# A change to a kernel

A Trainium2 kernel in Tile for eight cores. Each change is traced through the code before it is run; then its result is given, and at the end why.

## The reference

~~~python
import math
import jax, jax.numpy as jnp
from jax import lax
import numpy as np
D_MODEL = 2048
BATCH = 1
SEQ = 512
DEPTH = 1
EPS = 1e-6
MLA_HEADS = 8
QK_NOPE_DIM = 128
QK_ROPE_DIM = 64
V_HEAD_DIM = 128
QK_HEAD_DIM = QK_NOPE_DIM + QK_ROPE_DIM
Q_LORA_RANK = 512
KV_LORA_RANK = 512
MLA_WIDTH = MLA_HEADS * V_HEAD_DIM
CONV_GROUPS = 8
CONV_GROUP_DIM = 128
CONV_WIDTH = CONV_GROUPS * CONV_GROUP_DIM
MIX_WIDTH = MLA_WIDTH + CONV_WIDTH
CONV_KERNEL = 3
ROPE_THETA = 10000.0
Q_BLOCK = 128
IN_SPLITS = (Q_LORA_RANK, KV_LORA_RANK, QK_ROPE_DIM, CONV_WIDTH, CONV_WIDTH, CONV_WIDTH)
IN_WIDTH = sum(IN_SPLITS)
D_FF = 5632
kernel_name = "hymba_mla_shortconv_convffn_encoder_block"
def rmsnorm(x, g):
    xf = x.astype(jnp.float32)
    y = xf * lax.rsqrt(jnp.mean(xf * xf, axis=-1, keepdims=True) + EPS)
    return (y * g.astype(jnp.float32)).astype(x.dtype)
def conv3_centred(h, w):
    hp = jnp.pad(h, ((0, 0), (1, 1), (0, 0)))
    return hp[:, :-2] * w[0] + hp[:, 1:-1] * w[1] + hp[:, 2:] * w[2]
def rope_tables(seq, dim, dtype):
    pos = jnp.arange(seq, dtype=jnp.float32)
    inv_freq = 1.0 / (ROPE_THETA ** (jnp.arange(0, dim, 2, dtype=jnp.float32) / dim))
    ang = pos[:, None] * inv_freq[None, :]
    return jnp.cos(ang).astype(dtype), jnp.sin(ang).astype(dtype)
def apply_rope(x, cos, sin):
    half = x.shape[-1] // 2
    x1, x2 = x[..., :half], x[..., half:]
    c = cos[None, :, None, :]
    s = sin[None, :, None, :]
    return jnp.concatenate([x1 * c - x2 * s, x1 * s + x2 * c], axis=-1)
def dense_bidirectional_attention(q, k, v):
    b, s, h, dqk = q.shape
    dv = v.shape[-1]
    nb = s // Q_BLOCK
    scale = 1.0 / math.sqrt(dqk)
    qb = q.reshape(b, nb, Q_BLOCK, h, dqk).transpose(1, 0, 2, 3, 4)
    def one_block(q_blk):
        scores = jnp.einsum('bqhd,bkhd->bhqk', q_blk, k).astype(jnp.float32) * scale
        probs = jax.nn.softmax(scores, axis=-1).astype(v.dtype)
        return jnp.einsum('bhqk,bkhd->bqhd', probs, v)
    out = lax.map(one_block, qb)
    return out.transpose(1, 0, 2, 3, 4).reshape(b, s, h, dv)
def setup_float32(seed: int = 0) -> dict:
    key = jax.random.key(0)
    ks = jax.random.split(key, 20)
    f32 = jnp.float32
    def w(k, shape, fan_in):
        return jax.random.normal(k, shape, f32) * (fan_in ** -0.5)
    def gain(k, shape):
        return 1.0 + 0.02 * jax.random.normal(k, shape, f32)
    L = DEPTH
    return {
        "x": jax.random.normal(ks[0], (BATCH, SEQ, D_MODEL), f32),
        "attn_norm_g": gain(ks[1], (L, D_MODEL)),
        "w_in": w(ks[2], (L, D_MODEL, IN_WIDTH), D_MODEL),
        "q_a_norm_g": gain(ks[3], (L, Q_LORA_RANK)),
        "kv_a_norm_g": gain(ks[4], (L, KV_LORA_RANK)),
        "w_q_b": w(ks[5], (L, Q_LORA_RANK, MLA_HEADS * QK_HEAD_DIM), Q_LORA_RANK),
        "w_kv_b": w(ks[6], (L, KV_LORA_RANK, MLA_HEADS * (QK_NOPE_DIM + V_HEAD_DIM)), KV_LORA_RANK),
        "sc_conv_w": w(ks[7], (L, CONV_KERNEL, CONV_WIDTH), CONV_KERNEL),
        "out_norm_attn_g": gain(ks[8], (L, MLA_WIDTH)),
        "out_norm_conv_g": gain(ks[9], (L, CONV_WIDTH)),
        "w_o": w(ks[10], (L, MIX_WIDTH, D_MODEL), MIX_WIDTH),
        "ffn_norm_g": gain(ks[11], (L, D_MODEL)),
        "w_ffn_up": w(ks[12], (L, D_MODEL, 2 * D_FF), D_MODEL),
        "ffn_conv_w": w(ks[13], (L, CONV_KERNEL, 2 * D_FF), CONV_KERNEL),
        "ffn_conv_b": 0.01 * jax.random.normal(ks[14], (L, 2 * D_FF), f32),
        "w_ffn_down": w(ks[15], (L, D_FF, D_MODEL), D_FF),
        "final_norm_g": gain(ks[16], (D_MODEL,)),
    }
def reference_float32(x, attn_norm_g, w_in, q_a_norm_g, kv_a_norm_g, w_q_b, w_kv_b,
              sc_conv_w, out_norm_attn_g, out_norm_conv_g, w_o, ffn_norm_g,
              w_ffn_up, ffn_conv_w, ffn_conv_b, w_ffn_down, final_norm_g):
    b, s, _ = x.shape
    cos, sin = rope_tables(s, QK_ROPE_DIM, x.dtype)
    split_points = list(np.cumsum(IN_SPLITS)[:-1])
    for l in range(DEPTH):
        h = rmsnorm(x, attn_norm_g[l])
        z = h @ w_in[l]
        c_q, c_kv, k_rope, gate_b, gate_c, sc_h = jnp.split(z, split_points, axis=-1)
        q = (rmsnorm(c_q, q_a_norm_g[l]) @ w_q_b[l]).reshape(b, s, MLA_HEADS, QK_HEAD_DIM)
        q = jnp.concatenate([q[..., :QK_NOPE_DIM], apply_rope(q[..., QK_NOPE_DIM:], cos, sin)], axis=-1)
        kv = (rmsnorm(c_kv, kv_a_norm_g[l]) @ w_kv_b[l]).reshape(b, s, MLA_HEADS, QK_NOPE_DIM + V_HEAD_DIM)
        k_nope, v = kv[..., :QK_NOPE_DIM], kv[..., QK_NOPE_DIM:]
        k_pe = apply_rope(k_rope[:, :, None, :], cos, sin)
        k = jnp.concatenate([k_nope, jnp.broadcast_to(k_pe, (b, s, MLA_HEADS, QK_ROPE_DIM))], axis=-1)
        attn = dense_bidirectional_attention(q, k, v).reshape(b, s, MLA_WIDTH)
        y_conv = gate_b * conv3_centred(gate_c * sc_h, sc_conv_w[l])
        merged = jnp.concatenate([rmsnorm(attn, out_norm_attn_g[l]),
                                  rmsnorm(y_conv, out_norm_conv_g[l])], axis=-1)
        x = x + merged @ w_o[l]
        h = rmsnorm(x, ffn_norm_g[l])
        u = conv3_centred(h @ w_ffn_up[l], ffn_conv_w[l]) + ffn_conv_b[l]
        g, val = u[..., :D_FF], u[..., D_FF:]
        x = x + (jax.nn.silu(g) * val) @ w_ffn_down[l]
    return rmsnorm(x, final_norm_g)
_first_inputs = setup_float32
def setup_float32(seed=0):
    import zlib
    import numpy as np
    out = dict(_first_inputs(seed))
    spreads = {}
    factors = {'q_a_norm_g': 5.785,
     'kv_a_norm_g': 3.702,
     'out_norm_attn_g': 5.523,
     'out_norm_conv_g': 5.283,
     'ffn_norm_g': 5.075,
     'ffn_conv_b': 8.0,
     'final_norm_g': 2.907}
    for name, (base, spread) in spreads.items():
        noise = np.random.default_rng([zlib.crc32(name.encode()), seed]).standard_normal(out[name].shape)
        drawn = base * np.exp(spread * noise) if base else spread * noise
        out[name] = __import__('jax').numpy.asarray(drawn.astype(out[name].dtype))
    for name, factor in factors.items():
        out[name] = (out[name] * factor).astype(out[name].dtype)
    return out
_narrow_inputs = setup_float32
def setup_float32(seed=0):
    out = dict(_narrow_inputs(seed))
    wider = {'out_norm_attn_g': 3.41, 'out_norm_conv_g': 3.41, 'ffn_conv_b': 3.01, 'final_norm_g': 3.26}
    for name, times in wider.items():
        mean = out[name].mean()
        out[name] = (mean + times * (out[name] - mean)).astype(out[name].dtype)
    return out
_drawn_inputs = setup_float32
def setup_float32(seed=0):
    import zlib
    import numpy as np
    out = dict(_drawn_inputs(seed))
    spreads = {}
    factors = {}
    for name, (base, spread) in spreads.items():
        noise = np.random.default_rng([zlib.crc32(name.encode()), seed]).standard_normal(out[name].shape)
        drawn = base * np.exp(spread * noise) if base else spread * noise
        out[name] = __import__('jax').numpy.asarray(drawn.astype(out[name].dtype))
    for name, factor in factors.items():
        out[name] = (out[name] * factor).astype(out[name].dtype)
    return out
def setup_inputs():
    return {k: jnp.asarray(v).astype(jnp.bfloat16) for k, v in setup_float32(0).items()}
def reference(**inputs):
    out = reference_float32(**{k: v.astype(jnp.float32) for k, v in inputs.items()})
    return jax.tree.map(lambda v: v.astype(jnp.bfloat16), out)
~~~

## The kernel

This version passes the check below. Parts that the changes do not touch are left out, as marked.

~~~python
import math
import ml_dtypes
import numpy as np
from concourse import bass, mybir
BF = mybir.dt.bfloat16
F32 = mybir.dt.float32
HF = mybir.dt.float16
ACTF = mybir.ActivationFunctionType
OP = mybir.AluOpType
AX = mybir.AxisListType
PE = mybir.EngineType.PE
SP = mybir.EngineType.SP
EPS = 1e-6
S8 = ("core_a", "core_b", "hbm")
GROUPS = [list(range(8))]
NT = 4
# ... lines 17 to 29 left out
def _tables():
    pos = np.arange(512, dtype=np.float32)
# ... lines 32 to 34 left out
    rope = np.concatenate([cos, cos, -sin, sin], axis=0)
    eye = np.eye(128, dtype=np.float32)
    dup = np.zeros((128, 128), np.float32)
    for k in range(128):
        dup[k, k % 64] = 1.0
        dup[k, k % 64 + 64] = 1.0
    return np.concatenate([eye, dup], axis=1).astype(ml_dtypes.bfloat16), rope.astype(np.float16)
def kernel(tc, ins, outs):
    nc = tc.nc
    out = outs[0]
    V, A, G, T = nc.vector, nc.scalar, nc.gpsimd, nc.tensor
    x = ins["x"]
    w_in = ins["w_in"]
    def dep(later, earlier):
        tc.add_manual_dep(
            later.ins,
            earlier.ins.name,
            mybir.DependencyInfo(mybir.DependencyClass.Sync, mybir.DependencyReason.DATA),
            reason="load order",
        )
    from contextlib import ExitStack
# ... lines 56 to 62 stand in the diff
            return ps.tile(shape, dt, name=name, tag="small", bufs=2)
        tabb = cp.tile([128, 256], BF, name="tabb")
        eye = tabb[:, 0:128]
        dup = tabb[:, 128:256]
        ropet = cp.tile([128, 512], HF, name="ropet")
        rope = ropet[:]
        onesb = cp.tile([128, 128], BF, name="onesb")
# ... lines 70 to 79 stand in the diff
        uv = [cp.tile([128, 16, c], BF, name=f"uv{i}") for i, c in enumerate(UC)]
        wd = cp.tile([128, 5, 8, 256], BF, name="wd")
        wdh = cp.tile([128, 4, 256], BF, name="wdh")
        gfin = cp.tile([128, 256], BF, name="gfin")
        r3 = [cp.tile([128, 8, 516], BF, name=f"r3{h}") for h in range(2)]
        x2 = cp.tile([128, NT, 256], F32, name="x2")
        r2b = cp.tile([128, 512], F32, name="r2b")
        p1 = tc.sbuf_pool(name="p1", bufs=1)
        q1 = p1.__enter__()
        xT = [q1.tile([128, 8, 512], BF, name=f"xT{i}") for i in range(2)]
        rC = q1.tile([128, 8, 66], BF, name="rC")
        xra = q1.tile([64, 8, 256], BF, name="xra")
        xr = q1.tile([128, NT, 256], BF, name="xr")
        xo2 = q1.tile([64, 2048], BF, name="xo2")
        wg = [q1.tile([128, 16, 128], BF, name=f"wg{i}") for i in range(2)]
        wq = q1.tile([128, 4, 256], BF, name="wq")
        wkv = q1.tile([128, 4, 256], BF, name="wkv")
        payx = [q1.tile([128, 512], BF, name=f"payx{i}") for i in range(2)]
        payc = q1.tile([128, 66], BF, name="payc")
        pay1 = q1.tile([128, 512], HF, name="pay1")
        r1 = q1.tile([128, 8, 512], HF, name="r1")
        pays = q1.tile([128, 8], BF, name="pays")
        rs = q1.tile([128, 8, 8], BF, name="rs")
        payk = q1.tile([128, 64], HF, name="payk")
        rk = q1.tile([128, 8, 64], HF, name="rk")
        payy = [q1.tile([128, 260], BF, name=f"payy{h}") for h in range(2)]
        ry = [q1.tile([128, 8, 260], BF, name=f"ry{h}") for h in range(2)]
        payo = [q1.tile([128, 260], BF, name=f"payo{h}") for h in range(2)]
        ro = [q1.tile([128, 8, 260], BF, name=f"ro{h}") for h in range(2)]
        pay3 = [q1.tile([128, 516], BF, name=f"pay3{h}") for h in range(2)]
        rx2 = q1.tile([128, 512], F32, name="rx2")
        rx4 = q1.tile([128, NT], F32, name="rx4")
        gcol = q1.tile([128, 1], F32, name="gcol")
        ropeo = q1.tile([128, 64], F32, name="ropeo")
        roperx = q1.tile([128, 64], F32, name="roperx")
        csq = q1.tile([128, 512], BF, name="csq", tag="csq")
        qa_ = q1
        xo = qa_.tile([128, 1024], BF, name="xo", tag="xo")
        wc = qa_.tile([128, 16, 128], BF, name="wc", tag="wc")
        wkr = qa_.tile([128, 16, 128], BF, name="wkr", tag="wkr")
        sqj = qa_.tile([128, 1024], BF, name="sqj", tag="sqj")
        tab_np, rope_np = _tables()
        tab_d = nc.inline_tensor(tab_np, name="tabs")
        rope_d = nc.inline_tensor(rope_np, name="ropes")
        for h in range(2):
            nc.sync.dma_start(out=xo[64 * h:64 * h + 64, :], in_=x[0, :, h * 1024:(h + 1) * 1024])
        A.dma_start(out=tabb[:], in_=tab_d[:, :])
        A.dma_start(out=garow[:], in_=ins["attn_norm_g"][0].rearrange("(k p) -> k p", p=128))
        spid = nc.sync.partition_id()
        gpid = nc.gpsimd.partition_id()
        def win(off):
            return w_in[0, :, bass.ds(spid * 128 + off, 128)].rearrange("(k p) c -> p k c", p=128)
# ... lines 132 to 142 stand in the diff
        cc = es.enter_context(ExitStack())
        c1 = cc.enter_context(tc.collective(replica_groups=GROUPS, shared_outs=[b[:] for b in shared], sems=13))
        def hilo(dst, src, n):
            V.tensor_copy(dst[:, 0:n], src)
            return V.tensor_tensor(dst[:, n:2 * n], src, dst[:, 0:n], OP.subtract)
        def sumr(dst, rcv, n):
            V.tensor_reduce(dst, rcv.rearrange("p r (s t) -> p t r s", s=2), AX.XY, OP.add)
        def bcast(coll, i, dst, src, pat):
            inc = coll.remote_dma_broadcast_einops(dst[:], src[:], remote_sem=coll.sems[i], repeat=pat)
            coll.wait_inc(coll.sems[i], inc, acquire=[dst[:]])
            return coll.last_trigger
        P2 = "R p f -> S p R f"
        def rsqrt(dst, src):
            G.tensor_tensor(dst, src, mhalf[0:src.shape[0], 0:src.shape[-1]], OP.pow)
        def bc(name, r, dst, pool):
            hl = pool.tile([128, 2 * NT], BF, name=f"hl_{name}")
            hilo(hl[:], r, NT)
            for t in range(NT):
                for s in range(2):
                    T.matmul(dst[:, t * 128:(t + 1) * 128], hl[:, s * NT + t:s * NT + t + 1].to_broadcast([128, 128]), eye,
                             start=(s == 0), stop=(s == 1))
        pg = small("pg", [128, 16], BF)
# ... lines 165 to 178 left out
        ssx = q1.tile([128, 1], F32, name="ssx")
        A.activation(sqj[:], xo[:], ACTF.Square, accum_out=ssx[:])
        sxh = q1.tile([128, 2], BF, name="sxh")
        hilo(sxh[:], ssx[:], 1)
        pss = small("pss", [128, 1])
        for s in range(2):
            T.matmul(pss[:], dup, sxh[:, s:s + 1], start=(s == 0), stop=(s == 1))
        mse = q1.tile([128, 1], F32, name="mse")
        V.tensor_scalar(mse[:], pss[:], 1.0 / 2048, EPS, OP.mult, OP.add)
        rxo = q1.tile([128, 1], F32, name="rxo")
        rsqrt(rxo[:], mse[:])
        V.tensor_copy(payc[:, 64:65], rxo[:])
        V.tensor_copy(payc[:, 65:66], rxo[:])
        prx = small("prx", [128, 64])
        T.matmul(prx[:], payc[0:64, 64:65].to_broadcast([64, 128]), eye[0:64, 0:64], start=True, stop=True)
        lastx = V.tensor_copy(payc[:, 0:64], prx[:])
        bcast(c1, 0, rC, payc, P2)
        rxb = rC[:, :, 0:64]
        pv = small("pv", [128, 15], BF)
        T.transpose(pv[:], vrow[:], eye[0:15, 0:15])
        V.tensor_copy(vec[:], pv[:])
# ... lines 200 to 205 stand in the diff
            return xT[b // 4][:, :, c0:c0 + 64]
# ... lines 207 to 267 stand in the diff
        A.copy(qn[:], pqn[:])
        pqa = acc("pqa")
# ... lines 270 to 314 stand in the diff
            T.matmul(ss[:], qa[:, c], rk[:].rearrange("p r c -> p (r c)"), start=False, stop=True)
            V.tensor_reduce(mx[:, t:t + 1], ss[:], AX.X, OP.max)
# ... lines 317 to 388 stand in the diff
            nn = sums_ap.shape[2] // 2
            tmp = qb.tile([128, nn], F32, name=f"st_{tag}")
            sumr(tmp[:], sums_ap, nn)
            V.tensor_scalar(tmp[:], tmp[:], 1.0 / n, EPS, OP.mult, OP.add)
            rsqrt(dst, tmp[:])
        xc = qb.tile([128, NT, 256], F32, name="xc")
# ... lines 395 to 435 stand in the diff
                in_=w_dn[0].rearrange("(r q) c -> q r c", q=704)[j * 128:(j + 1) * 128])
        for half in range(2):
            nc.sync.dma_start(
                out=wdh[64 * half:64 * half + 64, :, :],
# ... lines 440 to 453 stand in the diff
        ar = [q2.tile([128, 8, 512], BF, name=f"ar{j}") for j in range(6)]
        r4 = [q2.tile([128, 8, 260], BF, name=f"r4{t}") for t in range(NT)]
        av = [q2.tile([128, 512], BF, name=f"av{j}") for j in range(6)]
        pay4 = [q2.tile([128, 260], BF, name=f"pay4{t}") for t in range(NT)]
        c2 = es.enter_context(tc.collective(
            replica_groups=GROUPS, shared_outs=[b[:] for b in ar + r4], sems=10))
        prs = [q2.tile([128, 514], BF, name=f"prs{i}") for i in range(3)]
        for i in range(3):
# ... lines 462 to 531 stand in the diff
            s4 = q2.tile([128, 1], F32, name=f"s4{t}")
            A.activation(s3[:], x3[:], ACTF.Square, accum_out=s4[:])
            V.tensor_tensor(pay4[t][:, 0:256], x3[:], gfin[:], OP.mult)
            hilo(pay4[t][:, 256:258], s4[:], 1)
            V.memset(pay4[t][:, 258:260], 0.0)
            bcast(c2, 6 + t, r4[t], pay4[t], P2)
            st = q2.tile([128, 1], F32, name=f"fs{t}")
            sumr(st[:], r4[t][:, :, 256:258], 1)
            V.tensor_scalar(st[:], st[:], 1.0 / 2048, EPS, OP.mult, OP.add)
            rf = q2.tile([128, 1], F32, name=f"rf{t}")
            G.tensor_tensor(rf[:], st[:], mhalf[:, 0:1], OP.pow)
            ot = q2.tile([128, 8, 256], BF, name=f"ot{t}", tag="ot", bufs=2)
            V.tensor_scalar(ot[:], r4[t][:, :, 0:256], rf[:], None, OP.mult)
            nc.sync.dma_start(out=out[0, t * 128:(t + 1) * 128, :], in_=ot[:].rearrange("p r c -> p (r c)"))
~~~

## The check

Each version is built for the chip and then run in the instruction-level simulator with its race detector on. The run must end, and the outputs must be finite and agree with the reference within bounds. A version can fail by a data race, a semaphore race, a deadlock, NaN or inf, wrong values, a read of memory that it has not written, or a refusal by the build. The simulator fills memory that was never written with NaN and refuses most reads of bytes that still belong to an earlier tile. Tile gives a tile its slot at its first write; tiles of one tag take their slots in the order in which the code first writes them, while other ready work may be reordered; a deadlock over slots is found when the kernel is built.

## Change 1, to the kernel above

~~~diff
--- before.py
+++ after.py
@@ -56,7 +56,7 @@
     with ExitStack() as es:
         cp = es.enter_context(tc.sbuf_pool(name="cp", bufs=1))
         ps = es.enter_context(tc.psum_pool(name="ps", bufs=1))
-        es.enter_context(tc.manual_schedule(engines={PE, SP}))
+        es.enter_context(tc.manual_schedule(engines={PE, SP, mybir.EngineType.Activation, mybir.EngineType.DVE, mybir.EngineType.Pool}))
         def acc(name, dt=F32, n=512):
             return ps.tile([128, n], dt, name=name, tag="acc", bufs=6)
         def small(name, shape, dt=F32):
@@ -70,10 +70,12 @@
         mhalf = cp.tile([128, 8], F32, name="mhalf")
         garow = cp.tile([16, 128], BF, name="garow")
         vrow = cp.tile([15, 128], BF, name="vrow")
-        urow = cp.tile([44, 128], BF, name="urow")
+        urow = cp.tile([8, 640], BF, name="urow")
+        mrow = cp.tile([4, 128], BF, name="mrow")
         ga = cp.tile([128, 16], F32, name="ga")
         vec = cp.tile([128, 15], F32, name="vec")
         uvec = cp.tile([128, 44], F32, name="uvec")
+        um = uvec[:, 40:44]
         wo = cp.tile([128, 16, 256], BF, name="wo")
         UC = (256, 448)
         ug = [cp.tile([128, 16, c], BF, name=f"ug{i}") for i, c in enumerate(UC)]
@@ -132,11 +134,19 @@
         nc.sync.dma_start(out=wc[:], in_=win(0))
         A.dma_start(out=vrow[0:4, :], in_=ins["q_a_norm_g"][0].rearrange("(k p) -> k p", p=128))
         A.dma_start(out=vrow[4:8, :], in_=ins["kv_a_norm_g"][0].rearrange("(k p) -> k p", p=128))
-        A.dma_start(out=ropet[:], in_=rope_d[:, :])
-        A.dma_start(out=vrow[8:9, :], in_=ins["out_norm_attn_g"][:, :])
-        A.dma_start(out=vrow[9:10, :], in_=ins["out_norm_conv_g"][:, :])
-        A.dma_start(out=vrow[10:12, :], in_=ins["ffn_norm_g"][0].rearrange("(k p) -> k p", p=128))
-        A.dma_start(out=vrow[12:15, :], in_=ins["sc_conv_w"][0])
+        nc.sync.dma_start(out=ropet[:], in_=rope_d[:, :])
+        nc.sync.dma_start(out=vrow[8:9, :], in_=ins["out_norm_attn_g"][:, :])
+        nc.sync.dma_start(out=vrow[9:10, :], in_=ins["out_norm_conv_g"][:, :])
+        nc.sync.dma_start(out=vrow[10:12, :], in_=ins["ffn_norm_g"][0].rearrange("(k p) -> k p", p=128))
+        nc.sync.dma_start(out=vrow[12:15, :], in_=ins["sc_conv_w"][0])
+        cw = ins["ffn_conv_w"][0].rearrange("t (h c) -> t h c", h=2)
+        cb = ins["ffn_conv_b"][0].rearrange("(h c) -> h c", h=2)
+        for tap in range(4):
+            src = cw[tap] if tap < 3 else cb
+            nc.sync.dma_start(out=urow[2 * tap:2 * tap + 2, :], in_=src[:, bass.ds(spid * 704, 640)])
+        for h in range(2):
+            nc.sync.dma_start(out=mrow[0:3, 64 * h:64 * h + 64], in_=cw[:, h, bass.ds(spid * 704 + 640, 64)])
+            nc.sync.dma_start(out=mrow[3:4, 64 * h:64 * h + 64], in_=cb[h:h + 1, bass.ds(spid * 704 + 640, 64)])
         V.memset(onesb[:], 1.0)
         V.memset(mhalf[:], -0.5)
         shared = [xT[0], xT[1], rC, r1, rs, rk, ry[0], ry[1], ro[0], ro[1], r3[0], r3[1], xra]
@@ -200,6 +210,10 @@
         goa, goc, gf = vec[:, 8:9], vec[:, 9:10], vec[:, 10:12]
         scw = vec[:, 12:15]
         G.tensor_copy(gcol[:], vec[:, bass.ds(gpid, 1)])
+        pw = small("pw", [128, 256])
+        for i in range(18):
+            T.matmul(pw[:], eye, tabb[:], start=True, stop=True, skip_group_check=True)
+        V.tensor_copy(mse[:], pw[:, 0:1])
         def xk(k):
             h, b = divmod(k, 8)
             c0 = (h * 4 + b % 4) * 64
@@ -207,61 +221,85 @@
         KORD = [0, 1, 2, 3, 8, 9, 10, 11, 4, 5, 6, 7, 12, 13, 14, 15]
         d = nc.sync.dma_start(out=wkv[:], in_=ins["w_kv_b"][0].rearrange("(k p) c -> p k c", p=128))
         dep(d, lastx)
-        nc.sync.dma_start(out=wq[:, :, 0:192], in_=ins["w_q_b"][0].rearrange("(k p) c -> p k c", p=128))
+        nc.sync.dma_start(out=wkr[:, :, 0:64], in_=w_in[0, :, 1024:1088].rearrange("(k p) c -> p k c", p=128))
+        for hh in range(2):
+            V.tensor_copy(rx4[64 * hh:64 * hh + 64, :], rC[64 * hh:64 * hh + 64, hh:8:2, 64])
         pc = acc("pc")
         for n, k in enumerate(KORD):
             T.matmul(pc[:], wc[:, k, :], xk(k), start=(n == 0), stop=(n == 15))
         pc3 = pc[:].rearrange("p (r t) -> p r t", r=8)
-        lastc = V.scalar_tensor_tensor(pay1[:].rearrange("p (r t) -> p r t", r=8), pc3, gcol[:], rxb, OP.mult, OP.mult)
+        A.activation(csq[:], pc[:], ACTF.Square)
+        V.scalar_tensor_tensor(pay1[:].rearrange("p (r t) -> p r t", r=8), pc3, gcol[:], rxb, OP.mult, OP.mult)
         bcast(c1, 1, r1, pay1, P2)
-        A.activation(csq[:], pc[:], ACTF.Square)
-        for hh in range(2):
-            V.tensor_copy(rx4[64 * hh:64 * hh + 64, :], rC[64 * hh:64 * hh + 64, hh:8:2, 64])
         pcs = small("pcs", [128, NT])
         for t in range(NT):
             T.matmul(pcs[:, t:t + 1], csq[:, t * 128:(t + 1) * 128], onesb[:, 0:1], start=True, stop=True)
         scs = q1.tile([128, NT], F32, name="scs")
         V.tensor_tensor(scs[:], pcs[:], rx4[:], OP.mult)
         V.tensor_tensor(scs[:], scs[:], rx4[:], OP.mult)
-        hilo(pays[:], scs[:], NT)
+        lasts = hilo(pays[:], scs[:], NT)
         bcast(c1, 2, rs, pays, P2)
-        d = nc.sync.dma_start(out=wkr[:, :, 0:64], in_=w_in[0, :, 1024:1088].rearrange("(k p) c -> p k c", p=128))
-        dep(d, lastc)
-        nc.sync.dma_start(out=wg[0][:], in_=win(1088 + 1024))
+        d = nc.sync.dma_start(out=wq[:, :, 0:192], in_=ins["w_q_b"][0].rearrange("(k p) c -> p k c", p=128))
+        dep(d, lasts)
+        G.tensor_copy(ropeo[:], ropet[:, bass.ds(gpid * 64, 64)])
+        V.tensor_tensor(roperx[:], ropeo[:], payc[:, 0:64], OP.mult)
+        V.tensor_copy(wkr[:, :, 64:96], wkr[:, :, 32:64])
+        V.tensor_copy(wkr[:, :, 96:128], wkr[:, :, 0:32])
+        pk = small("pk", [128, 64])
+        for k in range(16):
+            h, b = divmod(k, 8)
+            c0 = (h * 4 + b % 4) * 64
+            T.matmul(pk[:], wkr[:, k, :], payx[b // 4][:, c0:c0 + 64], start=(k == 0), stop=(k == 15))
+        kro = q1.tile([128, 64], HF, name="kro")
+        V.tensor_tensor(kro[:], pk[:], roperx[:], OP.mult)
+        pk2 = small("pk2", [128, 64])
+        T.matmul(pk2[:], dup, kro[:], start=True, stop=True)
+        lastk = V.tensor_copy(payk[:], pk2[:])
+        bcast(c1, 3, rk, payk, P2)
+        G.tensor_tensor(rx2[:].rearrange("p (r t) -> p r t", r=8), rxb, rxb, OP.mult)
+        d = nc.sync.dma_start(out=wg[0][:], in_=win(1088 + 1024))
+        dep(d, lastk)
         nc.sync.dma_start(out=wg[1][:], in_=win(1088 + 2048))
         wg.append(q1.tile([128, 16, 128], BF, name="wg2", tag="wc"))
         nc.sync.dma_start(out=wg[2][:], in_=win(1088))
         nc.sync.dma_start(out=xo2[:], in_=x[0, :, :])
-        G.tensor_copy(wq[:, :, 192:224], wq[:, :, 160:192])
-        G.tensor_copy(wq[:, :, 224:256], wq[:, :, 128:160])
-        G.tensor_copy(wkr[:, :, 64:96], wkr[:, :, 32:64])
-        G.tensor_copy(wkr[:, :, 96:128], wkr[:, :, 0:32])
-        G.tensor_copy(ropeo[:], ropet[:, bass.ds(gpid * 64, 64)])
-        V.tensor_tensor(roperx[:], ropeo[:], payc[:, 0:64], OP.mult)
         pz = {}
-        def conv_mm(i):
-            pz[i] = acc(f"pz{i}")
-            for n, k in enumerate(KORD):
+        def conv_mm(i, n0=0, n1=16):
+            if i not in pz:
+                pz[i] = acc(f"pz{i}")
+            for n in range(n0, n1):
+                k = KORD[n]
                 T.matmul(pz[i][:], wg[i][:, k, :], xk(k), start=(n == 0), stop=(n == 15))
-        def pz3(i):
-            return pz[i][:].rearrange("p (r t) -> p r t", r=8)
         qb = q1
-        qn = qb.tile([128, 512], HF, name="qn")
+        qn = qb.tile([128, 512], HF, name="qn", tag="qn")
         qa = qb.tile([128, 512], HF, name="qa")
         kn = qb.tile([128, 512], HF, name="kn")
         vv = qb.tile([128, NT, 128], BF, name="vv")
+        ssq = qb.tile([128, 2, NT], F32, name="ssq")
+        ssq8 = ssq[:].rearrange("p a b -> p (a b)")
+        rqk = qb.tile([128, 2, NT], F32, name="rqk")
+        rqs = qb.tile([128, NT], F32, name="rqs")
+        rkv = rqk[:, 1, :]
         pkn = acc("pkn")
         for k in range(4):
             T.matmul(pkn[:], wkv[:, k, 0:128], r1[:, 4 + k, :], start=(k == 0), stop=(k == 3))
-        ssq = qb.tile([128, 2, NT], F32, name="ssq")
         for i in range(2):
             sumr(ssq[:, i, :], rs[:, 4 * i:4 * i + 4, :], NT)
-        ssq8 = ssq[:].rearrange("p a b -> p (a b)")
         V.tensor_scalar(ssq8, ssq8, 1.0 / 512, EPS, OP.mult, OP.add)
-        rqk = qb.tile([128, 2, NT], F32, name="rqk")
         rsqrt(rqk[:].rearrange("p a b -> p (a b)"), ssq8)
-        rqs = qb.tile([128, NT], F32, name="rqs")
-        rkv = rqk[:, 1, :]
+        pvv = acc("pvv")
+        for t in range(NT):
+            for k in range(4):
+                T.matmul(pvv[:, t * 128:(t + 1) * 128], r1[:, 4 + k, t * 128:(t + 1) * 128], wkv[:, k, 128:256],
+                         start=(k == 0), stop=(k == 3))
+        prkv = acc("prkv")
+        bc("rkv", rkv, prkv, qb)
+        V.tensor_scalar(rqs[:], rqk[:, 0, :], 1.0 / math.sqrt(192.0), None, OP.mult)
+        rkvb = qb.tile([128, 512], F32, name="rkvb", tag="rkvb")
+        A.copy(rkvb[:], prkv[:])
+        V.tensor_copy(wq[:, :, 192:224], wq[:, :, 160:192])
+        V.tensor_copy(wq[:, :, 224:256], wq[:, :, 128:160])
+        V.tensor_tensor(kn[:], pkn[:], rkvb[:], OP.mult)
         pqn = acc("pqn")
         for k in range(4):
             T.matmul(pqn[:], wq[:, k, 0:128], r1[:, k, :], start=(k == 0), stop=(k == 3))
@@ -270,45 +308,22 @@
         for k in range(4):
             T.matmul(pqa[:], wq[:, k, 128:256], r1[:, k, :], start=(k == 0), stop=(k == 3))
         V.tensor_tensor(qa[:], pqa[:], rope, OP.mult)
-        prkv = acc("prkv")
-        bc("rkv", rkv, prkv, qb)
-        rkvb = qb.tile([128, 512], F32, name="rkvb", tag="rkvb")
-        A.copy(rkvb[:], prkv[:])
-        V.tensor_tensor(kn[:], pkn[:], rkvb[:], OP.mult)
-        V.tensor_scalar(rqs[:], rqk[:, 0, :], 1.0 / math.sqrt(192.0), None, OP.mult)
-        pvv = acc("pvv")
-        for t in range(NT):
-            for k in range(4):
-                T.matmul(pvv[:, t * 128:(t + 1) * 128], r1[:, 4 + k, t * 128:(t + 1) * 128], wkv[:, k, 128:256],
-                         start=(k == 0), stop=(k == 3))
         for t in range(NT):
             A.activation(vv[:, t, :], pvv[:, t * 128:(t + 1) * 128], ACTF.Copy, scale=rkv[:, t:t + 1])
-        pk = small("pk", [128, 64])
-        for k in range(16):
-            h, b = divmod(k, 8)
-            c0 = (h * 4 + b % 4) * 64
-            T.matmul(pk[:], wkr[:, k, :], payx[b // 4][:, c0:c0 + 64], start=(k == 0), stop=(k == 15))
-        kro = qa_.tile([128, 64], HF, name="kro")
-        V.tensor_tensor(kro[:], pk[:], roperx[:], OP.mult)
-        pk2 = small("pk2", [128, 64])
-        T.matmul(pk2[:], dup, kro[:], start=True, stop=True)
-        V.tensor_copy(payk[:], pk2[:])
-        bcast(c1, 3, rk, payk, P2)
-        G.tensor_tensor(rx2[:].rearrange("p (r t) -> p r t", r=8), rxb, rxb, OP.mult)
         inc = c1.remote_dma_broadcast_einops(xra[:], xo2[:], remote_sem=c1.sems[12], rearrange="R p (S c) -> S p R c")
         c1.wait_inc(c1.sems[12], inc, acquire=[xra[:]])
-        for hh in range(2):
-            G.tensor_copy(xr[64 * hh:64 * hh + 64, :, :], xra[:, hh:8:2, :])
-        conv_mm(0)
-        zs0 = qb.tile([128, 512], F32, name="zs0", tag="rkvb")
-        V.tensor_tensor(zs0[:], pz[0][:], rx2[:], OP.mult)
+        w_up = ins["w_ffn_up"]
+        def wup(base, c0, n):
+            return w_up[0, :, bass.ds(spid * 704 + base + c0, n)].rearrange("(k p) c -> p k c", p=128)
+        nc.sync.dma_start(out=wo[:], in_=ins["w_o"][0].rearrange("(k p) c -> p k c", p=128))
+        nc.sync.dma_start(out=ug[0][:], in_=wup(0, 0, 256))
         mx = qb.tile([128, NT], F32, name="mx")
         nb = qb.tile([128, NT], F32, name="nb")
         sm = qb.tile([128, NT], F32, name="sm")
         ri = qb.tile([128, NT], F32, name="ri")
         pr = [qb.tile([128, 512], BF, name=f"pr{t}") for t in range(NT)]
         pT = qb.tile([128, NT, 512], BF, name="pT", tag="wkr")
-        for t in range(NT):
+        def soft_a(t):
             ss = acc(f"ss{t}")
             c = slice(t * 128, (t + 1) * 128)
             T.matmul(ss[:], qn[:, c], kn[:], start=True, stop=False)
@@ -317,72 +332,83 @@
             V.scalar_tensor_tensor(nb[:, t:t + 1], mx[:, t:t + 1], -1.0, rqs[:, t:t + 1], OP.mult, OP.mult)
             A.activation(pr[t][:], ss[:], ACTF.Exp, bias=nb[:, t:t + 1], scale=rqs[:, t:t + 1],
                          accum_out=sm[:, t:t + 1])
+        def soft_b(t):
             V.reciprocal(ri[:, t:t + 1], sm[:, t:t + 1])
             V.tensor_scalar(pr[t][:], pr[t][:], ri[:, t:t + 1], None, OP.mult)
+        soft_a(0)
+        soft_a(1)
+        soft_b(0)
+        soft_a(2)
+        soft_b(1)
+        soft_a(3)
+        soft_b(2)
+        soft_b(3)
+        zs0 = qb.tile([128, 512], F32, name="zs0", tag="rkvb")
+        tp = qb.tile([128, 514], BF, name="tp")
+        cu = qb.tile([128, 512], F32, name="cu")
+        osq = qb.tile([128, 512], BF, name="osq")
+        conv_mm(0)
+        V.tensor_tensor(zs0[:], pz[0][:], rx2[:], OP.mult)
         conv_mm(1)
-        tp = qb.tile([128, 514], BF, name="tp")
         V.memset(tp[:, 0:1], 0.0)
         V.memset(tp[:, 513:514], 0.0)
-        cu = qb.tile([128, 512], F32, name="cu")
         V.tensor_tensor(tp[:, 1:513], pz[1][:], zs0[:], OP.mult)
-        A.activation(cu[:], tp[:, 1:513], ACTF.Copy, scale=scw[:, 1:2])
-        V.scalar_tensor_tensor(cu[:], tp[:, 0:512], scw[:, 0:1], cu[:], OP.mult, OP.add)
-        V.scalar_tensor_tensor(cu[:], tp[:, 2:514], scw[:, 2:3], cu[:], OP.mult, OP.add)
-        G.tensor_tensor(cu[:].rearrange("p (r t) -> p r t", r=8), cu[:].rearrange("p (r t) -> p r t", r=8), rxb, OP.mult)
-        osq = qb.tile([128, 512], BF, name="osq")
-        def pv_half(h):
-            for t in (2 * h, 2 * h + 1):
-                pp = acc("pp", BF, 512)
-                for k in range(NT):
-                    T.transpose(pp[:, k * 128:(k + 1) * 128], pr[t][:, k * 128:(k + 1) * 128], eye)
-                A.copy(pT[:, :, t * 128:(t + 1) * 128], pp[:].rearrange("p (k c) -> p k c", k=NT))
+        def pv_t(t):
+            pp = acc("pp", BF, 512)
+            for k in range(NT):
+                T.transpose(pp[:, k * 128:(k + 1) * 128], pr[t][:, k * 128:(k + 1) * 128], eye)
+            A.copy(pT[:, :, t * 128:(t + 1) * 128], pp[:].rearrange("p (k c) -> p k c", k=NT))
+        def pv_a(h):
             po = acc("po", F32, 256)
             hs = slice(h * 256, (h + 1) * 256)
             for k in range(NT):
                 T.matmul(po[:], vv[:, k, :], pT[:, k, hs], start=(k == 0), stop=(k == NT - 1))
             A.activation(osq[:, hs], po[:], ACTF.Square)
             V.tensor_scalar(payo[h][:, 0:256], po[:], goa, None, OP.mult)
+        def pv_b(h):
             pos = small("pos", [128, 2])
             for j in range(2):
                 t = 2 * h + j
                 T.matmul(pos[:, j:j + 1], osq[:, t * 128:(t + 1) * 128], onesb[:, 0:1], start=True, stop=True)
-            hilo(payo[h][:, 256:260], pos[:], 2)
+            last = hilo(payo[h][:, 256:260], pos[:], 2)
             bcast(c1, 4 + h, ro[h], payo[h], P2)
-        pv_half(0)
-        conv_mm(2)
-        pv_half(1)
+            return last
+        pv_t(0)
+        pv_t(1)
+        conv_mm(2, 0, 4)
+        pv_a(0)
+        A.activation(cu[:], tp[:, 1:513], ACTF.Copy, scale=scw[:, 1:2])
+        pv_t(2)
+        pv_t(3)
+        conv_mm(2, 4, 8)
+        lasto = pv_b(0)
+        d = nc.sync.dma_start(out=uv[0][:], in_=wup(5632, 0, 256))
+        dep(d, lasto)
+        V.scalar_tensor_tensor(cu[:], tp[:, 0:512], scw[:, 0:1], cu[:], OP.mult, OP.add)
+        V.scalar_tensor_tensor(cu[:], tp[:, 2:514], scw[:, 2:3], cu[:], OP.mult, OP.add)
+        cu3 = cu[:].rearrange("p (r t) -> p r t", r=8)
+        G.tensor_tensor(cu3, cu3, rxb, OP.mult)
+        pv_a(1)
+        conv_mm(2, 8, 12)
+        pv_b(1)
+        conv_mm(2, 12, 16)
+        for hh in range(2):
+            G.tensor_copy(xr[64 * hh:64 * hh + 64, :, :], xra[:, hh:8:2, :])
         yv = qb.tile([128, 512], BF, name="yv", tag="csq")
-        ysq = qb.tile([128, 512], BF, name="ysq")
+        ysq = qb.tile([128, 512], BF, name="ysq", tag="qn")
         for h in range(2):
             hs = slice(h * 256, (h + 1) * 256)
             V.tensor_tensor(yv[:, hs], pz[2][:, hs], cu[:, hs], OP.mult)
             A.activation(ysq[:, hs], yv[:, hs], ACTF.Square)
             V.tensor_scalar(payy[h][:, 0:256], yv[:, hs], goc, None, OP.mult)
+        def y_b(h):
             pys = small("pys", [128, 2])
             for j in range(2):
                 t = 2 * h + j
                 T.matmul(pys[:, j:j + 1], ysq[:, t * 128:(t + 1) * 128], onesb[:, 0:1], start=True, stop=True)
-            lasty = hilo(payy[h][:, 256:260], pys[:], 2)
+            last = hilo(payy[h][:, 256:260], pys[:], 2)
             bcast(c1, 6 + h, ry[h], payy[h], P2)
-        nc.sync.dma_start(out=wo[:], in_=ins["w_o"][0].rearrange("(k p) c -> p k c", p=128))
-        w_up = ins["w_ffn_up"]
-        def wup(base, c0, n):
-            return w_up[0, :, bass.ds(spid * 704 + base + c0, n)].rearrange("(k p) c -> p k c", p=128)
-        nc.sync.dma_start(out=ug[0][:], in_=wup(0, 0, 256))
-        d = nc.sync.dma_start(out=uv[0][:], in_=wup(5632, 0, 256))
-        dep(d, lasty)
-        for kind, (name, nrow) in enumerate((("ffn_conv_w", 3), ("ffn_conv_b", 1))):
-            src = ins[name][0] if nrow == 3 else ins[name][:, :]
-            for half in range(2):
-                for tap in range(nrow):
-                    r0 = (3 * kind + tap) * 11 + 5 * half
-                    nc.sync.dma_start(
-                        out=urow[r0:r0 + 5, :],
-                        in_=src[tap, bass.ds(spid * 704 + 5632 * half, 640)].rearrange("(j c) -> j c", c=128))
-                    r1_ = (3 * kind + tap) * 11 + 10
-                    nc.sync.dma_start(
-                        out=urow[r1_:r1_ + 1, 64 * half:64 * half + 64],
-                        in_=src[tap:tap + 1, bass.ds(spid * 704 + 5632 * half + 640, 64)])
+            return last
         ra = qb.tile([128, NT], F32, name="ra")
         rc = qb.tile([128, NT], F32, name="rc")
         def stat(dst, sums_ap, n, tag):
@@ -395,41 +421,69 @@
         x2h = qb.tile([128, NT, 256], BF, name="x2h", tag="sqj")
         ss2 = qb.tile([128, NT], F32, name="ss2")
         sj2 = qb.tile([128, 256], BF, name="sj2")
-        for h in range(2):
-            h2 = slice(2 * h, 2 * h + 2)
-            stat(ra[:, h2], ro[h][:, :, 256:260], 1024, f"ra{h}")
-            pat = acc(f"pat{h}")
-            for j in range(2):
-                t = 2 * h + j
-                o = pat[:, j * 256:(j + 1) * 256]
-                for k in range(8):
-                    T.matmul(o, ro[h][:, k, j * 128:(j + 1) * 128], wo[:, k, :], start=(k == 0), stop=(k == 7))
-                V.scalar_tensor_tensor(xc[:, t, :], o, ra[:, t:t + 1], xr[:, t, :], OP.mult, OP.add)
-            stat(rc[:, h2], ry[h][:, :, 256:260], 1024, f"rc{h}")
-            pcv = acc(f"pcv{h}")
-            for j in range(2):
-                t = 2 * h + j
-                o = pcv[:, j * 256:(j + 1) * 256]
-                for k in range(8):
-                    T.matmul(o, ry[h][:, k, j * 128:(j + 1) * 128], wo[:, 8 + k, :], start=(k == 0), stop=(k == 7))
-                V.scalar_tensor_tensor(x2h[:, t, :], o, rc[:, t:t + 1], xc[:, t, :], OP.mult, OP.add)
-                A.activation(sj2[:], x2h[:, t, :], ACTF.Square, accum_out=ss2[:, t:t + 1])
-            p2 = acc("p2", BF, 512)
+        pat, pcv = {}, {}
+        def attn_stat(h):
+            stat(ra[:, 2 * h:2 * h + 2], ro[h][:, :, 256:260], 1024, f"ra{h}")
+        def conv_stat(h):
+            stat(rc[:, 2 * h:2 * h + 2], ry[h][:, :, 256:260], 1024, f"rc{h}")
+        def attn_wo(t):
+            h, j = divmod(t, 2)
+            if j == 0:
+                pat[h] = acc(f"pat{h}")
+            o = pat[h][:, j * 256:(j + 1) * 256]
+            for k in range(8):
+                T.matmul(o, ro[h][:, k, j * 128:(j + 1) * 128], wo[:, k, :], start=(k == 0), stop=(k == 7))
+            V.scalar_tensor_tensor(xc[:, t, :], o, ra[:, t:t + 1], xr[:, t, :], OP.mult, OP.add)
+        def conv_wo(t):
+            h, j = divmod(t, 2)
+            if j == 0:
+                pcv[h] = acc(f"pcv{h}")
+            o = pcv[h][:, j * 256:(j + 1) * 256]
+            for k in range(8):
+                T.matmul(o, ry[h][:, k, j * 128:(j + 1) * 128], wo[:, 8 + k, :], start=(k == 0), stop=(k == 7))
+            V.scalar_tensor_tensor(x2h[:, t, :], o, rc[:, t:t + 1], xc[:, t, :], OP.mult, OP.add)
+            A.activation(sj2[:], x2h[:, t, :], ACTF.Square, accum_out=ss2[:, t:t + 1])
+        p2 = {}
+        def x2_tr(t):
+            h, j = divmod(t, 2)
+            if j == 0:
+                p2[h] = acc(f"p2{h}", BF, 512)
             for f in range(2):
-                for j in range(2):
-                    t = 2 * h + j
-                    T.transpose(p2[:, f * 256 + j * 128:f * 256 + j * 128 + 128], x2h[:, t, f * 128:(f + 1) * 128], eye)
-            for f in range(2):
-                A.activation(pay3[h][:, f * 256:(f + 1) * 256], p2[:, f * 256:(f + 1) * 256], ACTF.Copy, scale=gf[:, f:f + 1])
-            last3 = hilo(pay3[h][:, 512:516], ss2[:, 2 * h:2 * h + 2], 2)
+                T.transpose(p2[h][:, f * 256 + j * 128:f * 256 + j * 128 + 128], x2h[:, t, f * 128:(f + 1) * 128], eye)
+        def x2_send(h):
+            A.activation(pay3[h][:, 0:256], p2[h][:, 0:256], ACTF.Copy, scale=gf[:, 0:1])
+            V.tensor_scalar(pay3[h][:, 256:512], p2[h][:, 256:512], gf[:, 1:2], None, OP.mult)
+            last = hilo(pay3[h][:, 512:516], ss2[:, 2 * h:2 * h + 2], 2)
             bcast(c1, 8 + h, r3[h], pay3[h], P2)
             for j in range(2):
                 t = 2 * h + j
-                V.scalar_tensor_tensor(x2[:, t, :], pcv[:, j * 256:(j + 1) * 256], rc[:, t:t + 1], xc[:, t, :], OP.mult, OP.add)
+                V.scalar_tensor_tensor(x2[:, t, :], pcv[h][:, j * 256:(j + 1) * 256], rc[:, t:t + 1], xc[:, t, :], OP.mult, OP.add)
+            return last
+        attn_stat(0)
+        y_b(0)
+        lasty = y_b(1)
+        d = nc.sync.dma_start(out=ug[1][:], in_=wup(0, 256, 448))
+        dep(d, lasty)
+        attn_wo(0)
+        attn_wo(1)
+        attn_stat(1)
+        attn_wo(2)
+        conv_stat(0)
+        conv_wo(0)
+        conv_wo(1)
+        x2_tr(0)
+        conv_stat(1)
+        attn_wo(3)
+        x2_tr(1)
+        x2_send(0)
+        conv_wo(2)
+        conv_wo(3)
+        x2_tr(2)
+        x2_tr(3)
+        last3 = x2_send(1)
         w_dn = ins["w_ffn_down"]
-        d = nc.sync.dma_start(out=ug[1][:], in_=wup(0, 256, 448))
+        d = nc.sync.dma_start(out=uv[1][:], in_=wup(5632, 256, 448))
         dep(d, last3)
-        nc.sync.dma_start(out=uv[1][:], in_=wup(5632, 256, 448))
         for j in range(5):
             nc.sync.dma_start(
                 out=wd[:, j, :, :],
@@ -440,14 +494,28 @@
                 in_=w_dn[0].rearrange("(m h q) c -> h q m c", h=2, q=704)[half, 640:704])
         nc.sync.dma_start(out=gfin[:], in_=ins["final_norm_g"][:].unsqueeze(0).to_broadcast([128, 256]))
         pu = small("pu", [128, 44], BF)
-        T.transpose(pu[:], urow[:], eye[0:44, 0:44])
+        for j in range(5):
+            T.transpose(pu[:, 8 * j:8 * j + 8], urow[:, j * 128:(j + 1) * 128], eye[0:8, 0:8])
+        T.transpose(pu[:, 40:44], mrow[:], eye[0:4, 0:4])
         V.tensor_copy(uvec[:], pu[:])
-        r2 = qb.tile([128, NT], F32, name="r2")
-        for h in range(2):
-            stat(r2[:, 2 * h:2 * h + 2], r3[h][:, :, 512:516], 2048, f"r2{h}")
+        r2 = cp.tile([128, NT], F32, name="r2")
+        r2hl = cp.tile([128, 8], BF, name="r2hl")
         pr2 = acc("pr2")
-        bc("r2", r2[:], pr2, cp)
-        A.copy(r2b[:], pr2[:])
+        def r2_stat(h):
+            h2 = slice(2 * h, 2 * h + 2)
+            tmp = cp.tile([128, 2], F32, name=f"st_r2{h}")
+            sumr(tmp[:], r3[h][:, :, 512:516], 2)
+            V.tensor_scalar(tmp[:], tmp[:], 1.0 / 2048, EPS, OP.mult, OP.add)
+            rsqrt(r2[:, h2], tmp[:])
+            hilo(r2hl[:, 4 * h:4 * h + 4], r2[:, h2], 2)
+        def r2_bc(h):
+            for j in range(2):
+                t = 2 * h + j
+                for s in range(2):
+                    c = 4 * h + 2 * s + j
+                    T.matmul(pr2[:, t * 128:(t + 1) * 128], r2hl[:, c:c + 1].to_broadcast([128, 128]), eye,
+                             start=(s == 0), stop=(s == 1))
+            A.copy(r2b[:, h * 256:(h + 1) * 256], pr2[:, h * 256:(h + 1) * 256])
         cc.close()
         p1.__exit__(None, None, None)
         q2 = es.enter_context(tc.sbuf_pool(name="p2", bufs=1, reuse_waits="tile"))
@@ -462,70 +530,99 @@
             V.memset(prs[i][:, 0:1], 0.0)
             V.memset(prs[i][:, 513:514], 0.0)
         cnt = [0]
-        def up_mm(j, gate):
-            pu_ = acc(f"pu{j}{int(gate)}")
+        def up_mm(j, gate, halves=(0, 1)):
+            if (j, gate) not in pus:
+                pus[(j, gate)] = acc(f"pu{j}{int(gate)}")
+            pu_ = pus[(j, gate)]
             if j < 5:
                 w = (ug if gate else uv)[0 if j < 2 else 1]
                 c0 = (j if j < 2 else j - 2) * 128
-                parts = [(0, 128, w, c0, 128)]
             else:
-                parts = [(0, 64, ug[1], 384, 64), (64, 128, uv[1], 384, 64)]
-            for h in range(2):
+                w, c0 = wmix, 0
+            for h in halves:
                 for k in range(16):
-                    if j < 5:
-                        T.matmul(pu_[:, h * 256:(h + 1) * 256], w[:, k, c0:c0 + 128], r3[h][:, k // 2, (k % 2) * 256:(k % 2) * 256 + 256],
-                                 start=(k == 0), stop=(k == 15))
-                    else:
-                        T.matmul(pu_[:, h * 256:(h + 1) * 256], wmix[:, k, :], r3[h][:, k // 2, (k % 2) * 256:(k % 2) * 256 + 256],
-                                 start=(k == 0), stop=(k == 15))
+                    T.matmul(pu_[:, h * 256:(h + 1) * 256], w[:, k, c0:c0 + 128], r3[h][:, k // 2, (k % 2) * 256:(k % 2) * 256 + 256],
+                             start=(k == 0), stop=(k == 15))
             return pu_
+        pus = {}
         wmix = q2.tile([128, 16, 128], BF, name="wmix")
-        G.tensor_copy(wmix[:, :, 0:64], ug[1][:, :, 384:448])
-        G.tensor_copy(wmix[:, :, 64:128], uv[1][:, :, 384:448])
-        def up_ew(pu_, vidx, name):
+        def up_ew(pu_, w0, w1, w2, bb, name):
             p = prs[cnt[0] % 3]
             cnt[0] += 1
             u = q2.tile([128, 512], F32, name=f"u_{name}", tag="u", bufs=4)
             V.tensor_tensor(p[:, 1:513], pu_[:], r2b[:], OP.mult)
-            A.activation(u[:], p[:, 1:513], ACTF.Identity, scale=uvec[:, 11 + vidx:12 + vidx],
-                         bias=uvec[:, 33 + vidx:34 + vidx])
-            V.scalar_tensor_tensor(u[:], p[:, 0:512], uvec[:, vidx:vidx + 1], u[:], OP.mult, OP.add)
-            V.scalar_tensor_tensor(u[:], p[:, 2:514], uvec[:, 22 + vidx:23 + vidx], u[:], OP.mult, OP.add)
+            A.activation(u[:], p[:, 1:513], ACTF.Identity, scale=w1, bias=bb)
+            V.scalar_tensor_tensor(u[:], p[:, 0:512], w0, u[:], OP.mult, OP.add)
+            V.scalar_tensor_tensor(u[:], p[:, 2:514], w2, u[:], OP.mult, OP.add)
             return u
         def silu(dst, src):
             A.activation(dst, src, ACTF.Silu)
         sg = {}
-        for js in ((0, 1), (2, 3), (4,)):
-            for j in js:
-                u = up_ew(up_mm(j, True), j, f"g{j}")
-                s = q2.tile([128, 512], BF, name=f"sg{j}", tag="sg", bufs=3)
-                silu(s[:], u[:])
-                sg[j] = s
-            for j in js:
-                u = up_ew(up_mm(j, False), 5 + j, f"v{j}")
-                V.tensor_tensor(av[j][:], u[:], sg[j][:], OP.mult)
-                bcast(c2, j, ar[j], av[j], P2)
-        u = up_ew(up_mm(5, True), 10, "m")
+        def taps(j, half):
+            return [uvec[:, 8 * j + 2 * q + half:8 * j + 2 * q + half + 1] for q in range(4)]
+        def gate_ew(j):
+            u = up_ew(pus[(j, True)], *taps(j, 0), f"g{j}")
+            s = q2.tile([128, 512], BF, name=f"sg{j}", tag="sg", bufs=3)
+            silu(s[:], u[:])
+            sg[j] = s
+        def val_ew(j):
+            u = up_ew(pus[(j, False)], *taps(j, 1), f"v{j}")
+            V.tensor_tensor(av[j][:], u[:], sg[j][:], OP.mult)
+            bcast(c2, j, ar[j], av[j], P2)
+        r2_stat(0)
+        up_mm(0, True, (0,))
+        up_mm(1, True, (0,))
+        r2_bc(0)
+        r2_stat(1)
+        up_mm(0, True, (1,))
+        r2_bc(1)
+        gate_ew(0)
+        up_mm(1, True, (1,))
+        gate_ew(1)
+        for j in (0, 1):
+            up_mm(j, False)
+            val_ew(j)
+        G.tensor_copy(wmix[:, :, 0:64], ug[1][:, :, 384:448])
+        G.tensor_copy(wmix[:, :, 64:128], uv[1][:, :, 384:448])
+        for j in (2, 3):
+            up_mm(j, True)
+            gate_ew(j)
+        for j in (2, 3):
+            up_mm(j, False)
+            val_ew(j)
+        up_mm(5, True)
+        u = up_ew(pus[(5, True)], um[:, 0:1], um[:, 1:2], um[:, 2:3], um[:, 3:4], "m")
         s = q2.tile([128, 512], BF, name="sg5", tag="sg", bufs=3)
         silu(s[64:128, :], u[0:64, :])
         V.tensor_tensor(av[5][64:128, :], u[64:128, :], s[64:128, :], OP.mult)
         inc = c2.remote_dma_broadcast_einops(ar[5][64:128], av[5][64:128], remote_sem=c2.sems[5], repeat=P2)
         c2.wait_inc(c2.sems[5], inc, acquire=[ar[5][64:128]])
+        up_mm(4, True)
+        gate_ew(4)
+        up_mm(4, False)
+        val_ew(4)
         G.tensor_copy(ar[5][0:64, 1:8:2, :], ar[5][64:128, 0:8:2, :])
-        pd = [acc(f"pd{h}") for h in range(2)]
+        pd = [acc(f"pd{t}", F32, 256) for t in range(NT)]
         def dn(t, j, r, first, last):
-            o = pd[t // 2][:, (t % 2) * 256:(t % 2) * 256 + 256]
+            o = pd[t][:]
             if j < 5:
                 T.matmul(o, ar[j][:, r, t * 128:(t + 1) * 128], wd[:, j, r, :], start=first, stop=last,
                          skip_group_check=True)
             else:
                 T.matmul(o, ar[5][:, 2 * r + 1, t * 128:(t + 1) * 128], wdh[:, r, :], start=first, stop=last,
                          skip_group_check=True)
+        started = set()
+        def dn_j(t, j, last=False):
+            for r in range(8 if j < 5 else 4):
+                dn(t, j, r, t not in started, last and r == (7 if j < 5 else 3))
+                started.add(t)
+        for j in (0, 1):
+            for t in range(NT):
+                dn_j(t, j)
         for t in range(NT):
-            for j in range(6):
-                for r in range(8 if j < 5 else 4):
-                    dn(t, j, r, j == 0 and r == 0, j == 5 and r == 3)
-            o = pd[t // 2][:, (t % 2) * 256:(t % 2) * 256 + 256]
+            for j in (2, 3, 5, 4):
+                dn_j(t, j, j == 4)
+            o = pd[t][:]
             x3 = q2.tile([128, 256], F32, name=f"x3{t}", tag="x3", bufs=2)
             V.tensor_tensor(x3[:], o, x2[:, t, :], OP.add)
             s3 = q2.tile([128, 256], BF, name=f"s3{t}", tag="s3", bufs=2)
~~~

### Trace

1. Hunks in order.
- `manual_schedule` now also covers Activation, DVE and Pool.
- `urow` becomes [8, 640], `mrow` [4, 128] is new, `um` is columns 40:44 of `uvec`.
- `ropet` and seven rows of `vrow` load on SP; four `urow` and four `mrow` loads are added there.
- `pw` (tag small) gets 18 matmuls and one copy into `mse`.
- The loads of `wkr`, `wq`, `wg` and the k-rope block move; `csq` and `rx4` move up.
- Attention is cut into `soft_a`/`soft_b`, `pv_t`/`pv_a`/`pv_b`, `conv_mm` ranges; `qn` and `ysq` share tag `qn`.
- Output projection becomes `attn_wo`, `conv_wo`, `x2_tr`, `x2_send`.
- `uvec` is built by six transposes; `r2` statistics are split by half and moved to `cp`.
- Up projection by halves; `pd` becomes four tiles; the `dn` order changes.

2. Does fixing all five engine orders make a cycle? Each engine now runs in code order, so a cycle needs an instruction that waits on something written later in the code. The `dep` calls: `lastx`, `lasts`, `lastk`, `lasto`, `lasty`, `last3` are each assigned before the DMA that waits. `lastk` needs `pk2`, `kro`, `pk`, then `wkr`, whose load was issued before the SP wait on `lasts`. `wq` waits for `lasts`, which needs `csq` and `pcs` only. Broadcast waits follow their own triggers in the same order on all cores. Slots remain as the other possible source.

3. Tag acc, six slots, in first-write order on the printed lines: pc, pkn, pvv, prkv, pqn, pqa. ss0 to ss3, pz0 and pz1 need these six slots back: pc is read by `csq` and `pay1` earlier, pkn by `kn`, pvv by the `vv` copies, which precede `soft_a`, prkv by `rkvb`, pqn by `qn` and pqa by `qa`. Then pp(0) takes ss0, pp(1) ss1, pz2 ss2, po(0) ss3, pp(2) pz0 (`zs0`), pp(3) pz1 (`tp`), po(1) pp(0). All of those reads are earlier in the code; pz2 is read by `yv` before anything more is needed.
Next: pat0, pat1, pcv0, p20, pcv1, p21, six tiles. The next first writes are pus(0,True) and pus(1,True), after `x2_send(1)` has read the last. `pr2` is called early but first written in `r2_bc(0)`, third in that round; then (0,F), (1,F), (2,T), and (3,T) needs one slot back: `pr2` is last read in `r2_bc(1)`, (0,T) by `gate_ew(0)`. The four `pd` tiles come after `val_ew(4)`. No slot wait points forward.

4. Tag small, two slots: pg, pss, prx, pv, pw, pcs, pk, pk2, pos, pos, pys, pys, pu. Each reader is written before the second allocation after it: `pw` is read by `V.tensor_copy(mse[:], pw[:, 0:1])` before `pcs`. `pw` is 1 KiB, one bank. Six plus two slots give eight banks. `mse` is overwritten after `rsqrt(rxo[:], mse[:])` on Pool; that is a tracked write after read, and nothing reads `mse` later. Closed.

5. SBUF tags of one slot. `ysq` (512 bf16) and `qn` (512 fp16) are both 1024 bytes; the last read of `qn` is the matmul in `soft_a(3)`, before `ysq` is written. `zs0` follows `kn`'s read of `rkvb`. `pT` on tag `wkr` follows `pk`. `yv` follows `pcs`. `wg2` on tag `wc` loads after the `pc` matmuls.

6. Could the layout of `uvec` be permuted wrongly? `urow` rows are 2*tap+half, row 6/7 the bias. Transposing columns j*128.. into `pu[:, 8j:8j+8]` gives column 8j+2q+half, which `taps(j, half)` reads: j=0 value, q=0 gives 1; j=4, gate, q=3 gives 38; last value bias 39. `mrow` rows 0:3 are the taps and row 3 the bias, with gate channels in columns 0:64 and value channels in 64:128; `pu[:, 40:44]` is `um`. This matches `wmix`, gate 0:64 and value 64:128. All 44 columns are written before `V.tensor_copy(uvec[:], pu[:])`. The Trainium skill's PSUM page says a 2-byte transpose writes pairs into aligned words; offsets 16j and 80 bytes with counts 8 and 4 are even and aligned, so each element lands in place. Sliced sources: `cw[tap][:, ds(spid*704, 640)]` is [2, 640], `cw[:, h, ds]` is [3, 64], both the shapes of their destinations.

7. Do split accumulation groups lose sums? The PSUM page says a `first_mm` clears bits of the whole bank, not data. `conv_mm(2, …)` in four pieces starts only at n=0, and the interleaved `po`, `pp`, `pos` groups are in other banks. `up_mm(0, True, (0,))` finishes k=15 before the second half starts at k=0 in the same bank, so only bits are cleared. `attn_wo(3)` likewise follows a finished `attn_wo(2)`. `pd[t]` is now a bank each: `t not in started` starts at j=0, r=0; the order 0,1,2,3,5,4 adds 8·5+4 = 44 products and stops at j=4, r=7. Complete.

8. Bank conflicts: `x2_send` reads `p2[h]` on ScalarE and VectorE, `r2_bc(1)` writes the bank that ScalarE reads for half 0, and `csq`/`pay1` both read `pc`. These are same-tensor, same-bank pairs, which are serialized by dependency tracking; TensorE writes come from full 128-row operands. No unordered pair remains.

9. Values of `r2`: `hilo(r2hl[:, 4h:4h+4], …, 2)` puts high parts in 4h, 4h+1 and low in 4h+2, 4h+3; `c = 4h+2s+j` reads h=1, s=1, j=1 as 7. `tmp` is [128, 2] from columns 512:516, matching `hilo(pay3[h][:, 512:516], …, 2)`. Both halves of `r2b` are copied before `gate_ew(0)`. These tiles are in `cp`, so `p1` closing does not take them away.

10. Data order in the new sequence: `rx4` reads `rC` after broadcast 0; `rx2` is made before `zs0`; `cu` goes ScalarE copy, two VectorE adds, Pool multiply, then `yv`. `xr` is filled before `attn_wo(0)`. `attn_stat(1)` precedes `attn_wo(2)`, `conv_stat(0)` precedes `conv_wo(0)`, `conv_stat(1)` precedes `conv_wo(2)`; `xc[3]` is written in `attn_wo(3)` before `conv_wo(3)`. `x2` for t=0,1 comes from `pcv[0]`, still held. `sg` with three slots: sg3 takes sg0's, sg5 sg1's, sg4 sg2's, each after its `val_ew`. `wmix` is copied before `up_mm(5, True)`; `ug[1]` and `uv[1]` were loaded by then.

11. Space. `cp` in bytes per partition, rounded to 32: small tables 4192, `wo` 8192, `ug`+`uv` 45056, `wd` 20480, `wdh` 2048, `gfin` 512, `r3` 16512, `x2` 4096, `r2b` 2048, the `r2` group 128: 103264. `p1` tiles up to `sqj`: 89568. Later ones: statistics and small columns about 0.7 KiB, `qn`, `qa`, `kn`, `vv` 4096, `rkvb` 2048, `kro` 128, `pr` 4096, `tp` 1056, `cu` 2048, `osq` 1024, `xc` 4096, `sj2` 512: 19744 in all. Total 212576 against about 212,800. The previous version has about 212320 by the same count: `urow`, `mrow` and `r2` add about 1.4 KiB, and the shared `ysq` slot gives back 1024. The margin is about 200 bytes; tiles in the left-out lines 165 to 178 cannot be counted, so this is narrow but fits on the printed lines.

12. Engine legality: the moved copies of `wkr` and `wq` are VectorE SBUF to SBUF; Pool operands (`rx2`, `cu3`, `xr`, `wmix`) are all SBUF; `pay3`'s second half is a VectorE read of PSUM with an fp32 scalar `gf`. DMAs with `spid` are on SP, which owns that register. Legal.

13. Weighing: no fault is established. The nearest to one is SBUF space, with about 0.2 KiB spare. The riskiest new access is the per-column read of `uvec` through `taps`, closed by the loads at rows `2 * tap:2 * tap + 2` and the transposes into `pu[:, 8 * j:8 * j + 8]`. The slot order of step 3 closes the deadlock question. The forecast is a pass.

Verdict before the run: it passes the check (chance of passing: 82 in 100).

### Result

The version passed the check.

## Why change 1 passed

A near version gave wrong values:

~~~text
AssertionError: relative error 2.902502e-01 > 2e-2
assert 0.2902502463441476 < 0.02
~~~

From that version to this one:

~~~diff
--- before.py
+++ after.py
@@ -603,7 +603,7 @@
         val_ew(4)
         G.tensor_copy(ar[5][0:64, 1:8:2, :], ar[5][64:128, 0:8:2, :])
-        pd = [acc(f"pd{h}") for h in range(2)]
+        pd = [acc(f"pd{t}", F32, 256) for t in range(NT)]
         def dn(t, j, r, first, last):
-            o = pd[t // 2][:, (t % 2) * 256:(t % 2) * 256 + 256]
+            o = pd[t][:]
             if j < 5:
                 T.matmul(o, ar[j][:, r, t * 128:(t + 1) * 128], wd[:, j, r, :], start=first, stop=last,
@@ -623,5 +623,5 @@
             for j in (2, 3, 5, 4):
                 dn_j(t, j, j == 4)
-            o = pd[t // 2][:, (t % 2) * 256:(t % 2) * 256 + 256]
+            o = pd[t][:]
             x3 = q2.tile([128, 256], F32, name=f"x3{t}", tag="x3", bufs=2)
             V.tensor_tensor(x3[:], o, x2[:, t, :], OP.add)
~~~

The most breakable place is the reordered down projection. `for j in (0, 1):` now runs all four `t` before any group finishes, so four accumulation groups are open at once. The deciding rule is from the PSUM page of the Trainium skill: a `first_mm` matmul clears the written-bits of its whole 2 KiB bank in the quadrants written, and a later matmul without it overwrites where the bit is clear.

`pd = [acc(f"pd{t}", F32, 256) for t in range(NT)]` gives each group its own bank, since Tile pads a PSUM tile to a bank. One group's start then cannot touch another's bits.

The near version kept `acc(f"pd{h}") for h in range(2)`, with `t` = 0, 1 in one bank and 2, 3 in the other. The start of `t` = 1 clears the bits of `t` = 0. Its next matmul, `j` = 1, `r` = 0, overwrites the sum of `j` = 0. Rows of `t` = 0 and 2 lose 8 of 44 products, which fits the finite error of 2.902502e-01. `skip_group_check=True` stands on these matmuls.

The kernel before the change also shared banks, but finished all 44 products of one `t` before starting the next.

On a chip. No chip run of this version is shown, and a pass in the simulator leaves that open.

The trace in hindsight. The forecast was right, and step 7 decided it: a start clears the bank's bits, and `pd[t]` has its own bank. Three side claims are false. Step 2: `lasts` "needs `csq` and `pcs` only"; `scs` also multiplies by `rx4`, taken from `rC`. Step 8: "full 128-row operands"; the transposes of `urow` and `mrow` have 8 and 4 rows, and `prx` takes 64. Step 11: "add about 1.4 KiB"; `urow` and `mrow` add 1280 bytes, and the `r2` group's 128 bytes were already in the old version. The totals 212576 and 212320 recount correctly. Step 11 could not count left-out lines 165 to 178; the pass settles that the tiles fit.

To carry over. When a loop over accumulation groups is reordered so that several stay open, check that no two share a PSUM bank and quadrant while each uses its own start flag.
